# A change to a kernel

A Trainium2 kernel in raw Bass. Each change is traced through the code before it is run; then its result is given, and at the end why.

## The inputs

From the reference program:

~~~python
D_MODEL = 1024
BATCH = 1
SEQ = 1024
DEPTH = 1
N_META = 16
RMS_EPS = 1e-6
MASK_VALUE = -1e30
LB_FLOOR = 1e-30
S5_WIDTH = D_MODEL // 4
S5_GROUP_CH = 16
S5_GROUPS = S5_WIDTH // S5_GROUP_CH
S5_STATE = 64
S5_DT_MIN = 1e-3
S5_DT_MAX = 1e-1
HGRN_WIDTH = D_MODEL // 4
HGRN_HEADS = 4
HGRN_HEAD_DIM = HGRN_WIDTH // HGRN_HEADS
HGRN_CHUNK = 64
ATTN_WIDTH = D_MODEL // 2
ATTN_HEADS = 4
ATTN_V_DIM = ATTN_WIDTH // ATTN_HEADS
ATTN_QK_DIM = ATTN_V_DIM // 2
ATTN_BLOCK = 128
ROPE_THETA = 10000.0
MIX_WIDTH = S5_WIDTH + HGRN_WIDTH + ATTN_WIDTH
IN_SECTION_WIDTHS = (S5_WIDTH, HGRN_WIDTH, HGRN_WIDTH, HGRN_WIDTH, HGRN_WIDTH, ATTN_WIDTH, ATTN_WIDTH, ATTN_WIDTH)
IN_WIDTH = sum(IN_SECTION_WIDTHS)
MOE_GROUPS = 4
MOE_EXPERTS_PER_GROUP = 4
MOE_EXPERTS = MOE_GROUPS * MOE_EXPERTS_PER_GROUP
MOE_TOP_K = 2
MOE_FF = 512
kernel_name = 'hymba_s5_hgrn2_diffattn_hmoe'
~~~

The reference program's inputs, by name, type and shape:

~~~text
x: float32 [1, 1024, 1024]
meta_tokens: float32 [16, 1024]
norm_mix_g: float32 [1, 1024]
w_in: float32 [1, 1024, 2816]
s5_lambda_re: float32 [1, 16, 64]
s5_lambda_im: float32 [1, 16, 64]
s5_log_dt: float32 [1, 16]
s5_b_re: float32 [1, 16, 64, 16]
s5_b_im: float32 [1, 16, 64, 16]
s5_c_re: float32 [1, 16, 16, 64]
s5_c_im: float32 [1, 16, 16, 64]
s5_d: float32 [1, 256]
s5_w_glu: float32 [1, 256, 512]
hgrn_lower_bounds: float32 [1, 256]
hgrn_norm_g: float32 [1, 64]
diff_lambda_q1: float32 [1, 64]
diff_lambda_k1: float32 [1, 64]
diff_lambda_q2: float32 [1, 64]
diff_lambda_k2: float32 [1, 64]
diff_subln_g: float32 [1, 128]
w_out: float32 [1, 1024, 1024]
norm_ffn_g: float32 [1, 1024]
moe_w_group: float32 [1, 1024, 4]
moe_b_group: float32 [1, 4]
moe_w_expert: float32 [1, 1024, 16]
moe_b_expert: float32 [1, 16]
moe_w_gate: float32 [1, 16, 1024, 512]
moe_w_up: float32 [1, 16, 1024, 512]
moe_w_down: float32 [1, 16, 512, 1024]
final_norm_g: float32 [1024]
~~~

## The kernel

This version passes the check below. Parts that the changes do not touch are left out, as marked.

~~~python
from contextlib import ExitStack
import numpy as np
import concourse.bass as bass
from concourse import mybir
F32 = mybir.dt.float32
F32R = mybir.dt.float32r
BF16 = mybir.dt.bfloat16
I32 = mybir.dt.int32
ACT = mybir.ActivationFunctionType
ALU = mybir.AluOpType
AX = mybir.AxisListType
P = 128
D = 1024
KD = D // P
META = 16
X = 1024
L = META + X
NT = X // P
EPS = 1e-6
S5_G, S5_C, S5_N = 16, 16, 64
S5_T = P // S5_C
S5_K = L // S5_T
S5_KM = META // S5_T
HC = 64
HL = 6
# ... lines 26 to 29 left out
SLOTS = X * 2
# ... lines 31 to 36 left out
C_SIN = C_COS + L
C_END = C_SIN + L
# ... lines 39 to 43 left out
O_X = 9 * 1024 + 4 * L + 2 * X
RING = 4
O_C = 9 * 1024 + 8 * L + 6 * X
SPLIT = 5 * D + RING * 2 * D
def constants():
# ... lines 49 to 52 left out
    halves = [(np.ascontiguousarray(m, np.float32).view(np.uint32) >> 16).astype(np.uint16) for m in (mask, np.eye(P))]
    c[:, C_MASK:C_MASK + P] = np.concatenate(halves, axis=1).view(np.float32)
# ... lines 55 to 71 left out
    ang = (np.arange(L, dtype=np.float32)[:, None] * inv[None, :]).astype(np.float32)
    cos, sin = np.cos(ang).T, np.sin(ang).T
    c[:, C_COS:C_COS + L] = np.concatenate([cos] * 4)
    c[:, C_SIN:C_SIN + L] = np.concatenate([-sin, sin, -sin, sin])
# ... lines 76 to 83 left out
def build(nc, a, out):
    ctx = ExitStack()
    with ctx:
# ... lines 87 to 95 left out
        with (nc.sbuf_tensor("below_x", [P, O_X], F32), nc.sbuf_tensor("xsplit", [P, 2 * KD * L], F32R) as xsplit_tensor,
# ... lines 97 to 100 left out
        def view(off, *shape):
            n = int(np.prod(shape))
            v = mem[:, off:off + n]
            if len(shape) == 2:
                v = v.rearrange("p (a b) -> p a b", a=shape[0])
            if len(shape) == 3:
                v = v.rearrange("p (a b c) -> p a b c", a=shape[0], b=shape[1])
            return v
# ... lines 109 to 111 left out
        oU = oHF + 2 * L
        oHQ = oU + 2 * L
        oAK = oHQ + 2 * X
        oAQ = oAK + 4 * L
        oC = oAQ + 4 * X
        assert oC == O_C and oAK == O_X
        V = view(oV, 9, 1024)
        AK, HF, AQ, HQ = view(oAK, 4, L), view(oHF, 2, L), view(oAQ, 4, X), view(oHQ, 2, X)
        UP = view(oU, 2, S5_T, S5_K)
        XHI, XLO = (xsplit[:, i * KD * L:(i + 1) * KD * L].rearrange("p (k t) -> p k t", k=KD) for i in range(2))
        oRAW = oAK + 2 * KD * L + 3 * HALF_W
        oST = oAK + 2 * KD * L + 6 * HALF_W
# ... lines 124 to 127 left out
        RAW = [view(oRAW + r * HALF_W, 4, 256) for r in (0, 1, 2, 4)]
        ST = [view(oST + 384 * i, 384) for i in range(4)]
        SW = [view(o, 384) for o in (oV + 8288, oV + 8288 + 384, MEM - 384)]
        XN = view(oV, 9, 1024)
        JUNK, GAIN = view(oFIRST + 1024, 1024), view(oFIRST, 1024)
# ... lines 133 to 139 left out
        whi_ready, wlo_ready, half_used = sem("whi_ready"), sem("wlo_ready"), sem("half_used")
# ... lines 141 to 143 left out
        v_turned, v_copied, akq_loaded = sem("v_turned"), sem("v_copied"), sem("akq_loaded")
        dve_chain, act_chain, pool_chain = sem("dve_chain"), sem("act_chain"), sem("pool_chain")
        SECT = [("u", 0, 0), ("hq", 256, 0), ("hf", 512, 0), ("aq", 1280, 0), ("aq", 1536, 2), ("ak", 1792, 0), ("ak", 2048, 2),
                ("v", 768, 0), ("v", 1024, 256), ("v", 2304, 512), ("v", 2560, 768)]
        NS = len(SECT)
        CH = [(0, META + 2 * P), (META + 2 * P, META + 5 * P), (META + 5 * P, L)]
        jobs = [(0, m, c) for c in range(3) for m in range(2)] + [(s, m, c) for s in range(1, NS) for m in range(2) for c in range(3)]
# ... lines 151 to 164 left out
        aq_d = nc.dram_tensor("aq_d", (4, P, X), F32, kind="Internal").ap()
        ak_d = nc.dram_tensor("ak_d", (4, P, L), F32, kind="Internal").ap()
        def pool_project(pool, link):
            for h in range(2 * NS):
# ... lines 169 to 184 left out
        def sp_half(sp, h):
            s, k = h // 2, 4 * (h % 2)
            before = [x for x in range(h) if slot_of(x) == slot_of(h)]
            if before:
# ... lines 189 to 191 left out
                else:
                    sp.wait_ge(half_used, old // 2)
# ... lines 194 to 196 left out
        def sp_project(sp):
# ... lines 198 to 217 left out
            for g in range(2 * NS):
                s = g // 2
                if g % 2 == 0 and 1 <= s < NS - 1:
# ... lines 221 to 226 left out
                if g % 2 and 1 <= s < NS - 1:
# ... lines 228 to 249 left out
        def sp_rope_store(sp, r):
# ... lines 251 to 253 left out
            dst = aq_d[m][:, lo - META:hi - META] if SECT[s][0] == "aq" else ak_d[m][:, lo:hi]
# ... lines 255 to 260 left out
        def act_project(act, link):
# ... lines 262 to 278 left out
            for g in range(2 * NS):
# ... lines 280 to 291 left out
                if 4 <= g + 2 < 2 * NS:
# ... lines 293 to 305 left out
            act_v_copies(act, 2 * NS - 1)
        def act_v_copies(act, g):
            s, m, _ = jobs[3 * g]
            vc = slice(SECT[s][2] + P * m, SECT[s][2] + P * m + P)
            if g == 14:
                act.wait_ge(y_stored, 32 * S5_T)
# ... lines 312 to 321 left out
        def evacuate(act, n):
# ... lines 323 to 327 left out
            if kind == "u":
                ins = nc.scalar.copy(UP[:, m, :, lo // S5_T:hi // S5_T], b.rearrange("p (k s) -> p s k", s=S5_T))
# ... lines 330 to 407 left out
        def pe_project(pe):
# ... lines 409 to 413 left out
            for g in range(2, 2 * NS):
                s = g // 2
                for k in range(KD):
# ... lines 417 to 424 left out
                    if g % 2 and k == 3:
                        mm.then_inc(half_used, 1)
# ... lines 427 to 466 left out
        def dve_rope(dve, link, r):
# ... lines 468 to 470 left out
            cos, sin = con[:, C_COS:C_COS + L][:, cols_], con[:, C_SIN:C_SIN + L][:, cols_]
# ... lines 472 to 480 left out
        def take(*shape):
            nonlocal oS
            v = view(oS, *shape)
            oS += int(np.prod(shape))
            return v
        WIN = [take(S5_G, P), take(S5_G, P)]
        L1 = take(S5_G, S5_T + 1, S5_C)
        UC, UI, MJ, PR, PI, SPR, SPI = (take(S5_T + 1, S5_G) for _ in range(7))
        BX2 = mem[:, oS:oS + 2 * S5_G * S5_C]
        BB, BX = take(S5_G, S5_C), take(S5_G, S5_C)
        q = [take(S5_G) for _ in range(14)]
        SNI, SN = take(2, S5_G), take(2, S5_G)
        assert oS <= MEM
        TO = view(oU, S5_G, P)
        TA, TB = view(oV, 2080), view(oV + 2080, 2080)
        G3 = TA[:, 0:2048].rearrange("p (g s c) -> p g s c", g=S5_G, s=S5_T)
        H3 = TB[:, 0:2048].rearrange("p (g s c) -> p g s c", g=S5_G, s=S5_T)
        GW = [view(oV + 4160 + i * S5_G * P, S5_G, P) for i in range(2)]
        GA, GB = (v.rearrange("p g (s c) -> p g s c", s=S5_T) for v in GW)
# ... lines 500 to 503 left out
        US = view(oV + 2080, S5_G, S5_K)
        L2 = view(oV + 4160, S5_G, S5_T, S5_C)
        COS, SIN = (view(oV + 4160 + 2048 + i * GH * S5_K, GH, S5_K) for i in range(2))
        XR, YO = view(oV, GH, S5_K), view(oV + GH * S5_K, GH, P)
        XTMP = mem[:, oV:oV + GH * S5_K]
        MIX = [view(oU, 2, X), HQ, AQ]
        def mix(k):
            return MIX[0][:, k, :] if k < 2 else MIX[1][:, k - 2, :] if k < 4 else MIX[2][:, k - 4, :]
        up_d = nc.dram_tensor("up_d", (2 * P, S5_T, S5_K), F32, kind="Internal").ap()
        y_d = nc.dram_tensor("y_d", (2 * P, S5_T, P), F32, kind="Internal").ap()
# ... lines 514 to 518 left out
        y_done, y_copied, y_stored, y_loaded = sem("y_done"), sem("y_copied"), sem("y_stored"), sem("y_loaded")
# ... lines 520 to 526 left out
        def sp_s5_us(sp):
# ... lines 528 to 530 left out
            for s in range(S5_T):
                sp.dma_start(US[S5_C * s:S5_C * (s + 1)], src[s]).then_inc(us_loaded, 16)
        def sp_s5_toeplitz(sp):
            sp.wait_ge(pool_filled, 1)
            sp.wait_ge(prep_copied, 12)
            for s in range(S5_T):
                sp.dma_start(TO[S5_C * s:S5_C * (s + 1), :, S5_C * s:], HS[:, :, 0:P - S5_C * s]).then_inc(to_loaded, 16)
        def sp_s5_y(sp, half):
            sp.wait_ge(y_copied, 2 * half + 2)
            dst = y_d.rearrange("(g c) t k -> t c g k", c=S5_C)
            for t in range(S5_T):
                sp.dma_start(dst[t][:, GH * half:GH * half + GH], YO[S5_C * t:S5_C * (t + 1)]).then_inc(y_stored, 16)
# ... lines 543 to 560 left out
        def act_s5_y(act, b):
            act.wait_ge(y_done, b + 1)
            if b == 2:
                act.wait_ge(y_stored, 16 * S5_T)
# ... lines 565 to 670 left out
        def dve_s5_base(dve, link):
# ... lines 672 to 678 left out
            t3 = view(oV + 4160 + 2048, S5_G, S5_T, S5_C)
# ... lines 680 to 691 left out
        def dve_s5_tables(dve, link, half):
            if half:
                dve.wait_ge(y_done, 2)
            else:
                dve.wait_ge(to_loaded, 16 * S5_T)
            for o, e in ((COS, EC), (SIN, ES)):
                link(nc.vector.tensor_copy(o[:, :, 0:NE0], e[:, GH * half:GH * half + GH]))
            for m in (NE0 - 1, 2 * (NE0 - 1), 4 * (NE0 - 1)):
                angles(link, COS, SIN, m, min(m, S5_K - 1 - m), XTMP[:, 0:520], XTMP[:, 520:1040])
        def angles(link, cs, sn, m, n_new, ta, tb):
            tt = nc.vector.tensor_tensor
            G = cs.shape[1]
            sh = [P, G, n_new]
            pa, pb = (t[:, 0:G * n_new].rearrange("p (g k) -> p g k", g=G) for t in (ta, tb))
            bc, bs = (v[:, :, m:m + 1].to_broadcast(sh) for v in (cs, sn))
            ac, as_ = (v[:, :, 1:n_new + 1] for v in (cs, sn))
            oc, os_ = (v[:, :, m + 1:m + 1 + n_new] for v in (cs, sn))
            link(tt(pa, ac, bc, ALU.mult))
            link(tt(pb, as_, bs, ALU.mult))
            link(tt(oc, pa, pb, ALU.subtract))
            link(tt(pa, ac, bs, ALU.mult))
            link(tt(pb, as_, bc, ALU.mult))
            link(tt(os_, pa, pb, ALU.add))
        def dve_s5_unit(dve, link, u):
            tt = nc.vector.tensor_tensor
            lo, hi = UNITS[u]
            h = slice(lo % GH, lo % GH + hi - lo)
            w = (hi - lo) * S5_K
            dve.wait_ge(x_done, u + 1)
            a0, a1 = (ps[:, 6 + i, 0:w].rearrange("p (g k) -> p g k", k=S5_K) for i in range(2))
            link(tt(XR[:, h], a0, COS[:, h], ALU.mult))
            link(tt(a1, a1, SIN[:, h], ALU.mult))
            tt(XR[:, h], XR[:, h], a1, ALU.add).then_inc(x_turned, 1)
        def dve_s5_states(dve, link, half):
            tt = nc.vector.tensor_tensor
            dve.wait_ge(x_turned, 3 * half + 3)
            for g in range(GH):
                ins = nc.vector.tensor_tensor_scan(XR[:, g], MJ[:, 8, GH * half + g:GH * half + g + 1].to_broadcast([P, S5_K]), XR[:, g], 0.0,
                                                   ALU.mult, ALU.add)
            link(ins)
            tt(COS, COS, XR, ALU.mult).then_inc(w_ready, 1)
            tt(SIN, SIN, XR, ALU.mult).then_inc(w_ready, 1)
        def stt_neg(x, y):
            return nc.vector.scalar_tensor_tensor(x, x, -1.0, y, ALU.mult, ALU.subtract)
        def pe_s5_prep(pe, r):
            if r >= 2:
                pe.wait_ge(prep_copied, r - 1)
            if r < 8:
                pe.wait_ge(g_ready, r // 4 + 1)
            else:
                pe.wait_ge(l_ready, 1)
            for j in range(4):
                g = 4 * (r % 4) + j
                o = ps[:, 6 + r % 2, j * P:(j + 1) * P]
                if r < 8:
                    mm = nc.tensor.transpose(o, GW[r // 4][:, g], ident)
                else:
                    mm = nc.tensor.matmul(o[0:S5_C], BB[:, g], L1[:, g, 0:S5_T].rearrange("p t c -> p (t c)"), start=True, stop=True)
            mm.then_inc(prep_done, 1)
        def pe_s5_x(pe, u, now):
            lo, hi = UNITS[u]
            banks_read(pe, now)
            if u == 0:
                pe.wait_ge(us_loaded, 16 * S5_T)
                pe.wait_ge(prep_copied, 12)
            for g in range(lo, hi):
                for w in range(2):
                    mm = nc.tensor.matmul(ps[:, 6 + w, (g - lo) * S5_K:(g - lo + 1) * S5_K], WIN[w][:, g], US[:, g], start=True, stop=True)
            mm.then_inc(x_done, 1)
        def pe_s5_y(pe, b, now):
            banks_read(pe, now)
            pe.wait_ge(to_loaded, 16 * S5_T)
            pe.wait_ge(w_ready, 2 * (b // 2) + 2)
            for g in range(4 * b, 4 * b + 4):
                o = ps[:, 6 + b % 2, (g % 4) * P:(g % 4 + 1) * P]
                nc.tensor.matmul(o, TO[:, g], US[:, g, S5_KM:], start=True, stop=False)
                nc.tensor.matmul(o, L1[:, g, 1:].rearrange("p t c -> p (t c)"), COS[:, g % GH, S5_KM - 1:S5_K - 1], start=False, stop=False)
                mm = nc.tensor.matmul(o, L2[:, g].rearrange("p t c -> p (t c)"), SIN[:, g % GH, S5_KM - 1:S5_K - 1], start=False, stop=True)
            mm.then_inc(y_done, 1)
        CU = HF
        KK = KT_ = view(MEM - 2 * L, 2, L)
        ZT, RM = view(oS5, 2, L), view(oS5 + 2 * L, L)
        NLV = HL + 2
        NK = HL - 1
        DE = view(oS5, 3, 512)
# ... lines 777 to 788 stand in the diff
        QF = QE0.rearrange("p a b -> p (a b)")
        YT = QF[:, 0:2048].rearrange("p (m t k) -> p m t k", m=2, t=S5_T)
        WGLU = QF[:, 2048:3072].rearrange("p (k n) -> p k n", k=2)
        GT = [KE0.rearrange("p a b -> p (a b)")[:, 0:X], SH[0].rearrange("p a b -> p (a b)")]
        SGM = [HF[:, 0, 0:X], KK[:, 0, 0:X]]
        OSQ = [KP[:, hp, 0:X].rearrange("p (t c) -> p t c", t=NT) for hp in range(2)]
        GN, GS = sml[:, 40:104], sml[:, 104:232]
        LBD, LBE, LBW, LBV, LBF, LFL, OML, L1P, LC0 = (sml[:, 240 + 2 * i:242 + 2 * i] for i in range(9))
        DEC = [sml[:, 260 + 17 * i:277 + 17 * i] for i in range(2)]
        OMS, ORS = ([sml[:, o + 16 * i:o + 16 * i + 16] for i in range(2)] for o in (296, 328))
        MHALF, SQ1 = sml[:, 360:376], sml[:, 376:377]
        lb_dve, lb_act = sem("lb_dve"), sem("lb_act")
        silu_ready = sem("silu_ready")
        logs_ready, gaps_ready = sem("logs_ready"), sem("gaps_ready")
        cum_ready, qdec_ready, kd_ready, kdec_ready, qc_ready, kp_ready = (
            sem(n) for n in ("cum_ready", "qdec_ready", "kd_ready", "kdec_ready", "qc_ready", "kp_ready"))
        kt_turned, kt_copied, u_done, state_ready = sem("kt_turned"), sem("kt_copied"), sem("u_done"), sem("state_ready")
        d_ready, e_ready, qe_done, ke_done = sem("d_ready"), sem("e_ready"), sem("qe_done"), sem("ke_done")
        vp_loaded = [sem("vp_loaded0"), sem("vp_loaded1")]
        sc_done, p_ready, o_done, o_copied = sem("sc_done"), sem("p_ready"), sem("o_done"), sem("o_copied")
        osq_ready, oms_ready, ors_ready, oh_ready, ot_done, hgrn_done = (
            sem(n) for n in ("osq_ready", "oms_ready", "ors_ready", "oh_ready", "ot_done", "hgrn_done"))
        LN2_64 = float(64 * np.log(2.0))
        v_d = nc.dram_tensor("v_d", (X, 256), F32, kind="Internal").ap()
        LEVELS = [5, 4, 3, 2, 1, 0, "even", "odd"]
        def sp_store_v(sp):
            sp.wait_ge(v_copied, 6)
            for half in range(2):
                dst = v_d[512 * half:512 * half + 512].rearrange("(s t c) v -> c s t v", t=4, c=2)
                for c in range(2):
                    sp.dma_start(dst[c], V[64 * c:64 * c + 64, 1 + 4 * half:5 + 4 * half, 0:256]).then_inc(y_stored, 16)
        def sp_turned_v(sp, half):
            rows_ = v_d[512 * half:512 * half + 512].rearrange("(s c) v -> s c v", c=8)
            for q_, lv in enumerate(LEVELS):
                dst = VP[half][32 * (q_ % 4):32 * (q_ % 4) + 32, q_ // 4]
                if lv in ("even", "odd", 0):
                    sp.dma_start(dst, rows_[int(lv == "odd")::2]).then_inc(vp_loaded[half], 16)
                    continue
                h = 1 << lv
                if h >= 8:
                    for n in range(32 // h):
                        sp.dma_start(dst[n * h:n * h + h], rows_[2 * h * n:2 * h * n + h]).then_inc(vp_loaded[half], 16)
                else:
                    for i in range(h):
                        sp.dma_start(dst[i::h], rows_[i::2 * h]).then_inc(vp_loaded[half], 16)
        NVP = 3 + 1 + 2 + 4 + 4 + 2
# ... lines 835 to 844 stand in the diff
            sp.dma_start(WGLU, a["w_glu"].rearrange("(k p) n -> p k n", p=P)).then_inc(late_loaded, 16)
            sp.wait_ge(y_stored, 32 * S5_T)
            for m in range(2):
                sp.dma_start(YT[:, m], y_d[m * P:(m + 1) * P]).then_inc(y_loaded, 16)
# ... lines 849 to 857 stand in the diff
            link(nc.gpsimd.memset(MHALF, -0.5))
            for hp in range(2):
                pool.wait_ge(oms_ready, hp + 1)
                nc.gpsimd.tensor_tensor(ORS[hp], OMS[hp], MHALF, ALU.pow).then_inc(ors_ready, 1)
        def act_gates(act, link, step):
            f = nc.scalar.activation
            if step == 0:
                act.wait_ge(lb_dve, 1)
                f(LBE, LBD, ACT.Exp).then_inc(lb_act, 1)
                act.wait_ge(y_done, 4)
                act.wait_ge(proj_evac, 18)
                link(f(ZT, HF, ACT.Abs))
                link(f(ZT, ZT, ACT.Exp, scale=-1.0))
                f(ZT, ZT, ACT.Ln, bias=1.0).then_inc(logs_ready, 1)
                act.wait_ge(lb_dve, 2)
                f(LFL, LBF, ACT.Ln, scale=float(2.0 ** 64)).then_inc(lb_act, 1)
                f(L1P, OML, ACT.Ln).then_inc(lb_act, 1)
            elif step == 1:
                act.wait_ge(gaps_ready, 1)
                f(KT_, KT_, ACT.Exp).then_inc(logs_ready, 1)
            else:
                act.wait_ge(gaps_ready, 2)
                link(f(ZT, ZT, ACT.Abs))
                link(f(ZT, ZT, ACT.Exp, scale=-1.0))
                f(ZT, ZT, ACT.Ln, bias=1.0).then_inc(logs_ready, 1)
        def act_decays(act):
            f = nc.scalar.activation
            for hp in range(2):
                act.wait_ge(kd_ready, hp + 1)
                f(KP[:, hp], KP[:, hp], ACT.Exp).then_inc(kdec_ready, 1)
                f(DEC[hp][:, 0:1], CU[:, hp, META - 1:META], ACT.Exp)
                f(DEC[hp][:, 1:17], CU[:, hp, META + HC - 1::HC], ACT.Exp).then_inc(kdec_ready, 1)
        def act_level(act, u, lv):
            act.wait_ge(d_ready, 6 * u + lv + 1)
            de = DE[:, lv % 3] if lv else DE[:, 0, 1::2]
            nc.scalar.activation(de, de, ACT.Exp).then_inc(e_ready, 1)
        def act_hgrn(act, link):
            f = nc.scalar.activation
            act.wait_ge(proj_done, NJ)
            for hp in range(2):
                for b in range(3):
                    act.wait_ge(kt_turned, 3 * hp + b + 1)
                    if b == 0:
                        ins = nc.scalar.copy(KT[0:META, hp, 0], ps[0:META, 4 + hp, 0:P])
                    else:
                        ins = nc.scalar.copy(KT[:, hp, 4 * b - 3:4 * b + 1], ps[:, 2 * hp + b - 1, :].rearrange("p (t c) -> p t c", t=4))
                    ins.then_inc(kt_copied, 1)
                for lv in range(2 * hp, 2 * hp + 2):
                    act_level(act, 1, lv)
            for hp in range(2):
                f(QC[:, hp], CU[:, hp, META:], ACT.Exp).then_inc(qdec_ready, 1)
            for u, lo in ((1, 4), (2, 0)):
                for lv in range(lo, HL):
                    act_level(act, u, lv)
            for lv in range(3):
                act_level(act, 3, lv)
            act_outputs(act, 0)
            for lv in range(3, HL):
                act_level(act, 3, lv)
            act_turned_outputs(act, 0)
            for m in range(2):
                act.wait_ge(yu_ready, m + 1)
                f(GT[m], YT[:, m].rearrange("p t k -> p (t k)"), ACT.Gelu_apprx_tanh).then_inc(gelu_ready, 1)
            act_outputs(act, 1)
            for m in range(2):
                for h in range(2):
                    act.wait_ge(glu_done, 2 * m + h + 1)
                    f(SGM[m][:, 512 * h:512 * h + 512], ps[:, 6 + h, :], ACT.Sigmoid).then_inc(glu_gate, 1)
        def act_outputs(act, hp):
            for h in range(2):
                act.wait_ge(o_done, 8 * hp + 7 + h)
                nc.scalar.copy(OH[:, :, P * hp + 64 * h:P * hp + 64 * h + 64], ps[:, 4 + h, :].rearrange("p (t v) -> p t v", t=NT)).then_inc(o_copied, 1)
            act.wait_ge(o_copied, 2 * hp + 2)
            nc.scalar.activation(OSQ[hp], OH[:, :, P * hp:P * hp + P], ACT.Square).then_inc(osq_ready, 1)
        def act_turned_outputs(act, hp):
            for h in range(2):
                act.wait_ge(ot_done, 2 * hp + h + 1)
                nc.scalar.copy(mix(2 + hp)[:, 512 * h:512 * h + 512], ps[:, 6 + h, :]).then_inc(hgrn_done, 1)
        def dve_hgrn_bounds(dve, link):
            tt, ts = nc.vector.tensor_tensor, nc.vector.tensor_scalar
# ... lines 938 to 1019 left out
        def dve_s5_gated(dve, m):
            for h in range(2):
                dve.wait_ge(glu_done, 4 + 2 * m + h + 1)
                dve.wait_ge(glu_gate, 2 * m + h + 1)
                nc.vector.tensor_tensor(mix(m).rearrange("p (k t) -> p t k", t=S5_T)[:, 4 * h:4 * h + 4],
# ... lines 1025 to 1039 left out
        def dve_gated_outputs(dve, link, hp):
# ... lines 1041 to 1043 left out
            link(nc.vector.tensor_reduce(oms, OSQ[hp].rearrange("p t (h v) -> p t h v", h=2), AX.X, ALU.add))
# ... lines 1045 to 1058 left out
        def dve_level_step(dve, u, k):
# ... lines 1060 to 1065 left out
            if what == "queries":
                dve.wait_ge(e_ready, 6 * u + lv + 1)
                if u >= 2:
                    dve.wait_ge(sc_done, 4 * (u - 1))
# ... lines 1070 to 1072 left out
            if what == "keys":
                dve.wait_ge(e_ready, 6 * u + lv + 1)
                if u >= 2:
                    dve.wait_ge(sc_done, 4 * (u - 1))
# ... lines 1077 to 1087 left out
        def dve_masked(dve, j):
            hm = con[:, C_HM:C_HM + P].unsqueeze(1).to_broadcast([P, 4, P])
            for h in range(2):
                dve.wait_ge(sc_done, 2 * j + h + 1)
# ... lines 1092 to 1105 left out
        def pe_updates(pe, hp):
# ... lines 1107 to 1109 left out
            for c in [0] + list(range(1, 16, 2)) + list(range(2, 16, 2)):
                rr, t = (slice(0, META), 0) if c == 0 else (slice(64 * ((c - 1) % 2), 64 * ((c - 1) % 2) + 64), 1 + (c - 1) // 2)
                bank, col = u_place(c)
                for h in range(2):
                    mm = nc.tensor.matmul(ps[64 * h:64 * h + 64, bank, col:col + HC], KT[rr, hp, t, 64 * h:64 * h + 64],
# ... lines 1115 to 1156 left out
        def scores(pe, j):
# ... lines 1158 to 1163 left out
            for q_, lv in enumerate(LEVELS):
                for i in range(2):
                    for c in range(2):
                        ch = 4 * (j % 2) + 2 * i + c
                        t0 = 512 * half + 64 * ch
                        for h in range(2):
# ... lines 1170 to 1179 left out
                            if q_ == NLV - 1 and g == 3:
                                mm.then_inc(sc_done, 1)
        def outputs(pe, j):
# ... lines 1183 to 1193 left out
            for h in range(2):
                R = slice(64 * h, 64 * h + 64)
                pe.wait_ge(p_ready, 2 * j + h + 1)
                for i in range(2):
# ... lines 1198 to 1202 left out
                    for g in range(2):
                        for c in range(2):
                            mm = nc.tensor.matmul(o[c], PB[j % 2][h][:, 2 * i + c, 64 * g:64 * g + 64],
                                                  VP[half][:, g, 2 * tl + c, P * hp + 64 * h:P * hp + 64 * h + 64], start=False, stop=(g == 1))
                mm.then_inc(o_done, 1)
        oS = oC
        PR_ = [take(2, L) for _ in range(2)]
        AT = [take(9, P) for _ in range(2)]
        OA = take(2, 512)
        OSQA = take(512)
        assert oS <= oC + 2 * KD * FF
        oS = oC + 2 * KD * FF
        WO = take(KD, 1024)
        XN2, H1R, XT2 = take(2, D), take(2, D), take(2, KD, P)
        GF, WRT, LGR = take(D), take(KD, 32), take(NT, 20)
        RPART, FOLD = take(P), take(32)
        assert oS <= MEM
# ... lines 1220 to 1226 left out
        H1 = view(oV, NT, D)
        xn_d = nc.dram_tensor("xn_d", (X, D), F32, kind="Internal").ap()
        h1_d = nc.dram_tensor("h1_d", (X + P, D), F32, kind="Internal").ap()
# ... lines 1230 to 1335 left out
        def dve_maximum(dve, n, c):
# ... lines 1337 to 1339 left out
            nc.vector.tensor_reduce(NMX[:, 2 * (n % 2) + c:2 * (n % 2) + c + 1], logits(c)[:, KEY0:KEY0 + keys_of(n)], AX.X, ALU.max,
# ... lines 1341 to 1352 left out
        def dve_means(dve, link, p):
# ... lines 1354 to 1356 left out
            link(nc.vector.tensor_reduce(ASS, OSQA.rearrange("p (h v) -> p h v", h=4), AX.X, ALU.add))
# ... lines 1358 to 1373 left out
        def act_attention(act, link):
# ... lines 1375 to 1399 left out
            assert r == len(ring)
# ... lines 1401 to 1463 left out
        def pe_logits(pe, n):
            i, h = tile_of(n // 4), n % 4
            lo, hi = KEY0, KEY0 + keys_of(n)
            if n == 0:
                pe.wait_ge(akq_loaded, 32)
# ... lines 1469 to 1472 left out
            for k in range(0, hi, 512):
                s, e = max(k, lo), min(k + 512, hi)
                for c in range(2):
                    R = slice(64 * c, 64 * c + 64)
                    mm = nc.tensor.matmul(logits(c)[:, s:e], AQ[R, h, P * i:P * i + P], AK[R, h, s - lo:e - lo],
# ... lines 1478 to 1533 left out
        LG = take(NT, 20)
        GM, GX, GS_, GP = take(NT), take(NT, 4), take(NT), take(NT)
        OHG, VAL, MX = take(NT, 4), take(NT, 4), take(NT)
        IG, M1, O1, M2, O2, E2 = take(NT, 4), take(NT), take(NT, 4), take(NT), take(NT, 4), take(NT)
        EXO = take(NT, 4, 4)
        OK1, OK2 = take(NT, NE), take(NT, NE)
        RK, CNT, BLK, BASE, BCMP = take(NT, NE), take(NE), take(NE), take(NE), take(NE, 8)
        SLF, BLKF, REM, HOT = take(2, NT), take(2, NT), take(2, NT), take(2 * NT, NB)
        HOTR = take(NT, P).rearrange("p a b -> p (a b)").bitcast(BF16).rearrange("p (n r) -> p n r", r=P)
        HOTB = take(2 * NT, NB).rearrange("p a b -> p (a b)").bitcast(BF16).rearrange("p (n i b) -> p n i b", i=2, b=NB)
        OKB = take(NT, NE // 2).rearrange("p a b -> p (a b)").bitcast(BF16).rearrange("p (t e) -> p t e", t=NT)
        BEFORE, ALL = (take(P // 2).bitcast(BF16) for _ in range(2))
        HOTW = take(2 * NT, 2 * NB).rearrange("p a b -> p (a b)").bitcast(BF16).rearrange("p (n i b) -> p n i b", i=4, b=NB)
        WPART = take(3, NT).rearrange("p a b -> p (a b)").bitcast(BF16).rearrange("p (i n) -> p i n", i=3)
        WREST, IXT, FREE = take(2 * NT), take(NB), take(NB)
        CB, ECMP, EBF, IXF = take(NE), take(NB, NE), take(NB), take(NB)
        NEW, OLD, RUN, PRV, BUF, NHALF, NPR = take(NB), take(NB), take(NB), take(NB), take(NB), take(1), take(1)
        PCMP = take(NB // 2)
        assert oS <= NT * D
# ... lines 1553 to 1590 left out
        def dve_route(dve, link):
# ... lines 1592 to 1596 left out
            def first_of_max(oh, x, m):
                link(red(m, x, AX.X, ALU.max))
                link(tt(oh, x, b4(m), ALU.is_equal))
                link(tt(VAL, oh, con[:, C_DESC4:C_DESC4 + 4].unsqueeze(1).to_broadcast(s4), ALU.mult))
                link(red(MX, VAL, AX.X, ALU.max))
# ... lines 1602 to 1612 left out
            link(red(IG, EXO.rearrange("p t g e -> p t e g"), AX.X, ALU.add))
# ... lines 1614 to 1624 left out
            link(red(BLK, BCMP, AX.X, ALU.add))
# ... lines 1626 to 1631 left out
            for k, o in enumerate((OK1, OK2)):
                link(tt(o, o, RK, ALU.mult))
                link(red(SLF[:, k], o, AX.X, ALU.add))
# ... lines 1635 to 1650 left out
            link(red(GS_, GX, AX.X, ALU.add))
# ... lines 1652 to 1664 left out
            link(red(EBF, ECMP, AX.X, ALU.add))
# ... lines 1666 to 1693 left out
            link(red(NPR, PCMP, AX.X, ALU.add))
# ... lines 1695 to 1732 left out
        SG, HE = take(FF), take(FF)
        XG = con[:, C_COS:C_COS + 2 * D].rearrange("p (b n) -> p b n", b=2)
        YE = par[:, P_B1:P_END]
        assert oS <= oC
        GFN = view(oC, D)
        NOUT = 3
        OUTB = view(oC + D, NOUT, D)
        OHT = xsplit[:, oC + 6 * D - O_X:oC + 8 * D - O_X].rearrange("p (b t q) -> p b t q", b=2, q=P)
        SQF = view(oC + 8 * D, D)
# ... lines 1742 to 2049 left out
        def sp_final(sp, pairs):
            sp.wait_ge(ye_stored, 32 * pairs - 32)
            sp.dma_start(H1, h1_d[0:X].rearrange("(t p) d -> p t d", p=P)).then_inc(late_loaded, 16)
# ... lines 2053 to 2170 left out
def kernel(**inputs):
# ... lines 2172 to 2176 left out
    out = nc.dram_tensor("out", (X, D), F32, kind="ExternalOutput").ap()
    build(nc, a, out)
    r = run_bass_kernel_spmd(nc, [arrays], core_ids=[0])
    return np.asarray(r.results[0]["out"]).reshape(1, X, D)
~~~

## The check

Each version is built for the chip and then run in the instruction-level simulator with its race detector on. The run must end, and the outputs must be finite and agree with the reference within bounds. A version can fail by a data race, a semaphore race, a deadlock, NaN or inf, wrong values, a read of memory that it has not written, or a refusal by the build. The simulator fills memory that was never written with NaN and refuses most reads of bytes that still belong to an earlier tile.

## Change 1, to the kernel above

~~~diff
--- before.py
+++ after.py
@@ -777,12 +777,13 @@
         KE0, QE0 = view(oS5 + 3 * 512, NK, 256), view(oS5 + 3 * L, HL, 512)
         assert 3 * 512 + NK * 256 <= 3 * L and oS5 + 3 * L + HL * 512 <= MEM - 2 * L
         KP = con[:, C_COS:C_END].rearrange("p (a t) -> p a t", a=2)
-        KT, KE1 = view(oAK, 2, 9 * P).rearrange("p a (t d) -> p a t d", t=9), view(oAK + 2 * 9 * P, NK, 256)
-        assert 2 * 9 * P + NK * 256 <= 4 * L
+        KT, KE1 = view(oAQ, 2, 9 * P).rearrange("p a (t d) -> p a t d", t=9), view(oAQ + 2 * 9 * P, NK, 256)
+        assert 2 * 9 * P + NK * 256 <= 4 * X
         oS = oC
         QC, QE1, OH, SH = take(2, X), take(HL, 512), take(NT, 256), [take(X // HC, HC) for _ in range(2)]
         PB = [[take(4, P) for _ in range(2)] for _ in range(2)]
-        VP = [view(oAQ, 2, 8 * 256), take(2, 8 * 256)]
+        VP = [view(oAK, 2, 8 * 256), take(2, 8 * 256)]
+        assert 2 * 8 * 256 <= 4 * L
         VP = [v.rearrange("p g (c v) -> p g c v", c=8) for v in VP]
         assert oS <= oS5
         QE, KE = (QE0, QE1), (KE0, KE1)
@@ -835,10 +836,11 @@
         def sp_hgrn(sp):
             sp.wait_ge(params_loaded, 64)
             sp.dma_start(GS, a["subln_g"].to_broadcast([P, P])).then_inc(params_loaded, 16)
+            sp.wait_ge(half_used, NS - 1)
+            sp.wait_ge(y_stored, 32 * S5_T + 64)
+            sp_turned_v(sp, 0)
             sp.wait_ge(proj_done, NJ)
             sp.wait_ge(v_turned, NV)
-            sp.wait_ge(y_stored, 32 * S5_T + 64)
-            sp_turned_v(sp, 0)
             sp.wait_ge(u_done, 2)
             sp_turned_v(sp, 1)
             sp.wait_ge(sc_done, 12)
@@ -849,9 +851,9 @@
             for i in range(4):
                 sp.wait_ge(rope_stored[i], 16 * NR // 4)
             sp.wait_ge(o_done, 12)
+            sp.dma_start(AK, ak_d.rearrange("m p t -> p m t")).then_inc(akq_loaded, 16)
+            sp.wait_ge(sc_done, 16)
             sp.dma_start(AQ, aq_d.rearrange("m p t -> p m t")).then_inc(akq_loaded, 16)
-            sp.wait_ge(sc_done, 16)
-            sp.dma_start(AK, ak_d.rearrange("m p t -> p m t")).then_inc(akq_loaded, 16)
         def pool_hgrn(pool, link):
             pool.wait_ge(proj_done, NJ)
             nc.gpsimd.memset(QE1, 0.0).then_inc(pool_filled, 1)
~~~

### Trace

1. Hunks in order.
- Hunk 1 swaps two homes. `KT` and `KE1` move from `oAK` to `oAQ`, `VP[0]` moves from `oAQ` to `oAK`, and the size asserts follow.
- Hunk 2, `sp_hgrn`: the `y_stored` wait and `sp_turned_v(sp, 0)` move ahead of the `proj_done` and `v_turned` waits, behind a new `half_used >= NS - 1`.
- Hunk 3: the `AK` load now follows `o_done >= 12`, and the `AQ` load follows `sc_done >= 16`. Both still increment `akq_loaded`.

2. Sizes. `KT` is 2*9*128 = 2304 floats and `KE1` is 5*256 = 1280, so 3584 <= 4096. `VP[0]` is 2*8*256 = 4096 <= 4160. Both asserts hold. No take() grows, so the total is unchanged.

3. What lies under `oAK` during projection? `oAK == O_X` is the start of `xsplit`. `XHI` holds 8*1040 = 8320 floats there, and slice k covers 1040k to 1040k+1040. `VP[0]` covers 0 to 4096, inside k = 0..3, which end at 4160. `XLO` starts at 8320 and is untouched. `oAQ` is at 4160, where k = 4..7 live. The early writes therefore need only the last reads of `XHI` k = 0..3 to be finished.

4. Does `half_used >= NS - 1` mean that? NS = 11, so the value is 10. The increment is `if g % 2 and k == 3: mm.then_inc(half_used, 1)`, in the k loop of `for g in range(2, 2 * NS)`. Odd g are 3, 5, ..., 21, ten increments: g = 3 gives 1, g = 11 gives 5, g = 21 gives 10. The value 10 arrives with the last matmul issued for k = 3 of the final g. The later ones, k = 4..7, read from float 4160 upward.

5. Could the section 0 code, partly left out, add an eleventh increment and make 10 early? The ring wait `sp.wait_ge(half_used, old // 2)` releases an even half of section s at value s. With an extra increment from section 0, value s would arrive at section s-1 and the ring would be overwritten while read. The passing count therefore fixes value s to section s, and 10 to section 10. The Trainium skill's TensorE page states that matmuls start and end in program order, so earlier k <= 3 reads are finished too. The exact matmul order within k is left out, but the increment sits at the level of the k body.

6. Is the source ready? `sp_s5_y` gives 2*8*16 = 256 on `y_stored` and `sp_store_v` gives 4*16 = 64. The wait is 32*8+64 = 320, the full sum. The DMA page warns that an intermediate value can be filled by another DMA when two DMAs in flight share a semaphore; the full sum does prove landing. `v_d` is complete before it is read.

7. Does the missing `v_turned` wait expose staging? `ST` starts at `oAK + 2*KD*L + 6*HALF_W`, above 16640, and `SW` is at `oV + 8288` and near `MEM`. `VP[0]` touches none. `VP[1]` begins 2048+3072+2048+2048+2048 = 11264 past `oC`, or 19520 past `oAK`, where staging may lie. Its load still follows `proj_done`, `v_turned` and `u_done`.

8. Could moving the wait deadlock? `half_used` 10 precedes the end of projection on the same PE stream, and the old code waited for all of that. The SP stores needed for 320 were already required at this point. Nothing new is asked of a later SP instruction, so no cycle appears.

9. `KT` at `oAQ`: `act_hgrn` begins with `act.wait_ge(proj_done, NJ)`, so k = 4..7 are finished. `pool_hgrn` also waits for `proj_done` before its first memset. The same waits covered the old home, which was equally inside `XHI`.

10. Reload of `AK` over `VP[0]`. `o_done` gains 2 per j, so 12 covers j = 0..5, units 0 to 2. The printed output waits finish pair 0 at 8; the line computing `half` is left out. The former `AQ` load over `VP[0]` used this same 12, and that reader set has not changed. The 64 floats beyond `VP[0]` have no new user. The preceding `VP[0]` DMA is ordered through the PE reads.

11. Reload of `AQ` over `KT` and `KE1`. `sc_done` gains 2 per j over eight j, so 16 ends every score read of `KE1`. `KT` was read by `pe_updates`, earlier on PE. `pe_logits` waits for `akq_loaded` 32, the sum of both loads, so their order is immaterial.

12. No fault emerges. The riskiest new access is the early DMA into `VP[0]` over `XHI` k = 0..3, closed by `half_used` 10 at g = 21, k = 3. The two reloads have exchanged guards together with tenants. Residual doubt is in left-out lines. The forecast is a pass.

Verdict before the run: it passes the check (chance of passing: 88 in 100).

### Result

The version passed the check. It also gave the right result on a Trainium2 chip.

## Why change 1 passed

A near version deadlocked:

~~~text
DeadlockException: Deadlock detected!
simulate(): machine quiescent with 20 timeline(s) still parked — deadlock:
  core 0 I-11707: parked on SemWait { wait: SyncWait { sync_type: semaphore, id: 186, ant_name: Some("oms_ready"), wait_mode: sem_ge_imm, wait_value: Some(1), wait_reg: None }, receive_overhead_ns: 35 }
  core 0 I-1918: parked on SemWait { wait: SyncWait { sync_type: semaphore, id: 175, ant_name: Some("d_ready"), wait_mode: sem_ge_imm, wait_value: Some(17), wait_reg: None }, receive_overhead_ns: 8 }
[cut]
~~~

From that version to this one:

~~~diff
--- before.py
+++ after.py
@@ -837,5 +837,5 @@
             sp.wait_ge(params_loaded, 64)
             sp.dma_start(GS, a["subln_g"].to_broadcast([P, P])).then_inc(params_loaded, 16)
-            sp.wait_ge(half_used, NS)
+            sp.wait_ge(half_used, NS - 1)
             sp.wait_ge(y_stored, 32 * S5_T + 64)
             sp_turned_v(sp, 0)
~~~

The riskiest access is the early `sp_turned_v(sp, 0)` DMA into `VP[0]`, at `oAK` floats 0 to 4096. There `XHI` k = 0..3 (0 to 4160) feeds the projection matmuls. `sp.wait_ge(half_used, NS - 1)` orders it. `mm.then_inc(half_used, 1)` fires under `if g % 2 and k == 3` in `range(2, 2 * NS)`: g = 3, 5, ..., 21, ten increments, and NS - 1 = 10. The tenth comes at the last g, 21, with the k = 3 matmul, and the Trainium skill's TensorE page says matmuls complete in program order. Later k read from 4160 up, where `KT` and `KE1` now live; their first writers wait for `proj_done`.

The near version waited for `half_used` 11, one more than is ever produced. SP never passes that line, so neither `sp_turned_v` call is issued. The message parks on `d_ready` 17, which is `act_level` u = 2, lv = 4 (6*2 + 4 + 1), and on `oms_ready` 1. Likely the outputs that need `VP[0]` stall PE, then the level steps held by `sc_done`, then `osq_ready` and `oms_ready`. The SP wait itself lies in the cut part. The deciding rule is from the code: a wait may not exceed the total of its increments. What happens with a value below 10 is not run.

The trace in hindsight. The forecast was right. Step 4 decided it: ten odd g from 3 to 21, so 10 is both reachable and the last. The near run bears this out from above, since 11 hung, and settles the doubt raised in step 5 about an eleventh increment. Recounted: 320 on `y_stored`, 3584 against 4096, `VP[1]` at 11264 past `oC` and 19520 past `oAK`, 64 spare floats, `sc_done` 16. Among the steps resting on left-out lines: step 4 for the matmul order within a k, step 7 for other staging users, step 10 for which j read half 0, where it leans on the old guard of 12. The pass supports these on the simulated schedule, and the chip result agrees.

To carry over. When a DMA is moved ahead of an end-of-phase wait onto a finer semaphore, count that semaphore's increments over the whole loop, skipped trips included. The wait may not exceed the total of its increments, and it must follow the last read of exactly the bytes being overwritten.
